# A change to a kernel

A Trainium2 kernel in Tile. Each change is traced through the code before it is run; then its result is given, and at the end why.

## The inputs

From the reference program:

~~~python
D_MODEL = 2048
BATCH = 1
SEQ = 256
DEPTH = 2
N_MIXERS = 2
N_ATTN_LAYERS = (DEPTH + N_MIXERS - 1) // N_MIXERS
N_RNN_LAYERS = DEPTH // N_MIXERS
GRID_W = 64
ROPE_THETA = 10000.0
HEAD_DIM = 128
N_Q_HEADS = D_MODEL // HEAD_DIM
N_KV_HEADS = 4
GQA_GROUP = N_Q_HEADS // N_KV_HEADS
Q_BLOCK = 128
ROPE_AXIS_DIM = HEAD_DIM // 2
ROPE_FREQS = ROPE_AXIS_DIM // 2
QKV_DIM = (N_Q_HEADS + 2 * N_KV_HEADS) * HEAD_DIM
D_RNN = D_MODEL
RNN_BLOCK_W = 256
RNN_BLOCKS = D_RNN // RNN_BLOCK_W
CONV_W = 4
CONV_LEFT = 2
CONV_RIGHT = CONV_W - 1 - CONV_LEFT
LRU_C = 8.0
D_FF = -(-8 * D_MODEL // (3 * 256)) * 256
EPS = 1e-6
kernel_name = "hybrid_axial_gqa_rglru_encoder"
_drawn_inputs = setup_inputs
def setup_inputs(seed: int = 0) -> dict:
    key = jax.random.key(seed)
    ks = jax.random.split(key, 24)
    f32 = jnp.float32
    def nrm(k, shape, fan_in):
        return jax.random.normal(k, shape, f32) * (fan_in ** -0.5)
    def small(k, shape, scale=0.01):
        return jax.random.normal(k, shape, f32) * scale
    u = jax.random.uniform(ks[15], (N_RNN_LAYERS, 2, D_RNN), f32, minval=0.9, maxval=0.999)
    s_lam = u ** (1.0 / LRU_C)
    rnn_lambda = jnp.log(s_lam) - jnp.log1p(-s_lam)
    return {
        "x": jax.random.normal(ks[0], (BATCH, SEQ, D_MODEL), f32),
        "norm_mix": 1.0 + small(ks[1], (DEPTH, D_MODEL), 0.02),
        "norm_ffn": 1.0 + small(ks[2], (DEPTH, D_MODEL), 0.02),
        "attn_w_qkv": nrm(ks[3], (N_ATTN_LAYERS, D_MODEL, QKV_DIM), D_MODEL),
        "attn_q_gain": 1.0 + small(ks[4], (N_ATTN_LAYERS, HEAD_DIM), 0.02),
        "attn_k_gain": 1.0 + small(ks[5], (N_ATTN_LAYERS, HEAD_DIM), 0.02),
        "attn_w_o": nrm(ks[6], (N_ATTN_LAYERS, N_Q_HEADS * HEAD_DIM, D_MODEL), N_Q_HEADS * HEAD_DIM),
        "rnn_w_in": nrm(ks[7], (N_RNN_LAYERS, D_MODEL, 2 * D_RNN), D_MODEL),
        "rnn_conv_w": nrm(ks[8], (N_RNN_LAYERS, CONV_W, D_RNN), CONV_W),
        "rnn_conv_b": small(ks[9], (N_RNN_LAYERS, D_RNN)),
        "rnn_w_a": nrm(ks[10], (N_RNN_LAYERS, 2, RNN_BLOCKS, RNN_BLOCK_W, RNN_BLOCK_W), RNN_BLOCK_W),
        "rnn_b_a": small(ks[11], (N_RNN_LAYERS, 2, D_RNN)),
        "rnn_w_i": nrm(ks[12], (N_RNN_LAYERS, 2, RNN_BLOCKS, RNN_BLOCK_W, RNN_BLOCK_W), RNN_BLOCK_W),
        "rnn_b_i": small(ks[13], (N_RNN_LAYERS, 2, D_RNN)),
        "rnn_lambda": rnn_lambda,
        "rnn_w_out": nrm(ks[14], (N_RNN_LAYERS, D_RNN, D_MODEL), D_RNN),
        "ffn_w_gate": nrm(ks[16], (DEPTH, D_MODEL, D_FF), D_MODEL),
        "ffn_w_up": nrm(ks[17], (DEPTH, D_MODEL, D_FF), D_MODEL),
        "ffn_w_down": nrm(ks[18], (DEPTH, D_FF, D_MODEL), D_FF),
    }
def setup_inputs(seed=0):
    import zlib
    import numpy as np
    out = dict(_drawn_inputs(seed))
    spreads = {}
    factors = {'norm_mix': 3.765,
     'norm_ffn': 2.669,
     'attn_q_gain': 8.0,
     'attn_k_gain': 8.0,
     'rnn_b_a': 44.938,
     'rnn_b_i': 32.626,
     'rnn_conv_b': 3.228}
    for name, (base, spread) in spreads.items():
        noise = np.random.default_rng([zlib.crc32(name.encode()), seed]).standard_normal(out[name].shape)
        drawn = base * np.exp(spread * noise) if base else spread * noise
        out[name] = __import__('jax').numpy.asarray(drawn.astype(out[name].dtype))
    for name, factor in factors.items():
        out[name] = (out[name] * factor).astype(out[name].dtype)
    return out
~~~

## The kernel

This version passes the check below. Parts that the changes do not touch are left out, as marked.

~~~python
from contextlib import ExitStack
from functools import partial
import numpy as np
import concourse.bacc as bacc
import concourse.bass as bass
import concourse.tile as tile
from concourse import mybir
from concourse._compat import with_exitstack
from concourse.bass_utils import run_bass_kernel_spmd
F32 = mybir.dt.float32
F32R = mybir.dt.float32r
AF = mybir.ActivationFunctionType
ALU = mybir.AluOpType
AX = mybir.AxisListType
P = 128
S = 256
D = 2048
KT = D // P
NQ = 16
NKV = 4
GROUP = NQ // NKV
NBLK = 8
# ... lines 23 to 28 stand in the diff
NCOL = D // WIDE
FOUR = WIDE // P
COMMON = {"nsq", "nr", "nrt", "rsq_s", "nj", "ndg", "nrb"}
LOW = {"cb", "xc", "gl"}
EPS = 1e-6
# ... lines 34 to 47 stand in the diff
WHEN_LAST = (5, 9, 13, 17, 19, 20, 21, 24, 24, 25, 26, 27, 33, 39, 39)
# ... lines 49 to 64 stand in the diff
    act, dve, pool, pe, sync = nc.scalar, nc.vector, nc.gpsimd, nc.tensor, nc.sync
    cst = ctx.enter_context(tc.tile_pool(name="cst", bufs=1))
    wp = ctx.enter_context(tc.tile_pool(name="wp", bufs=3))
    xp = ctx.enter_context(tc.tile_pool(name="xp", bufs=16))
    tp = ctx.enter_context(tc.tile_pool(name="tp", bufs=2))
    scope = [tp]
    ps_a = ctx.enter_context(tc.tile_pool(name="ps_a", bufs=4, space=bass.MemoryType.PSUM))
    ps_m = ctx.enter_context(tc.tile_pool(name="ps_m", bufs=4, space=bass.MemoryType.PSUM))
    ffn_scope = ctx.enter_context(ExitStack())
    uid = [0]
    def nm(s):
        uid[0] += 1
        return f"{s}_{uid[0]}"
    def tmp(tag, shape=(P, S), dt=F32, bufs=2):
        pl = tp if tag in COMMON else scope[-2] if tag in LOW else scope[-1]
        return pl.tile(list(shape), dt, tag=tag, name=nm(tag), bufs=bufs)
    newest = {}
    def follow(i, j):
        tc.add_manual_dep(
            i.ins, j.ins.name,
            mybir.DependencyInfo(mybir.DependencyClass.NoSync, mybir.DependencyReason.DATA),
            reason="order",
        )
        return i
    line = {}
    def in_line(eng, i):
        if eng in line:
# ... lines 92 to 95 left out
    def load_half(src, n, pieces=1, then=None, before=None):
        raw = wp.tile([P, HALF, P], F32, tag="raw", name=nm("raw"), bufs=5)
        hi = wp.tile([P, HALF, P], F32R, tag="hi", name=nm("hi"), bufs=5)
        lo = wp.tile([P, HALF, P], F32R, tag="lo", name=nm("lo"), bufs=5)
        newest["load"] = sync.dma_start(out=raw[:, :n, :], in_=src[:, :n, :])
        newest["raw"] = raw
        if then:
            then()
        if before:
            before(raw)
        for i in range(pieces):
            sl = slice(i * n // pieces, (i + 1) * n // pieces)
            newest["tiles"] = hi, lo
            newest["cast"] = in_line("act", act.copy(hi[:, sl, :], raw[:, sl, :]))
            in_line("dve", dve.tensor_tensor(lo[:, sl, :], raw[:, sl, :], hi[:, sl, :].bitcast(F32), ALU.subtract))
        return [(hi[:, i, :], lo[:, i, :]) for i in range(n)]
    def halves(src, kt):
        return [(src[:, a : min(a + HALF, kt), :], min(HALF, kt - a)) for a in range(0, kt, HALF)]
    def wide(name):
        src = w[name]
        return [(src[c, i], HALF) for c in range(src.shape[0]) for i in range(src.shape[1])]
    def pair_plan(steps, together):
        return [(n, (0, 1)) for n in steps[:together]] + [(n, (j,)) for j in range(2) for n in steps[together:]]
    def unit_seven(i):
        return THREE[1:] if i == 0 else THREE
    def unit_plan(i):
        steps = range(KT // 2) if i else FIRST_STEPS
# ... lines 123 to 130 left out
    def ffn_order(l, base):
        units = [wide(f"w_gate{l}"), wide(f"w_up{l}")]
        seq, i = [], 0
        def add(k, cols, forms):
            if k in forms:
                seven_at.append(base + len(seq))
            seq.extend(src[j + k] for src, j in cols)
        for p, n in enumerate(PARTS):
            for _ in range(n // FOUR):
                unit = i // (KT // 2)
                for k, cols in unit_plan(unit):
                    add(k, [(units[j], i) for j in cols], unit_seven(unit))
                i += KT // 2
            down = wide(f"w_down{l}_{p}")
            for c in range(0, len(down), n):
                alone = l == 0 and p == len(PARTS) - 1 and c > 0
                for k, cols in down_plan(n // 2, alone):
# ... lines 148 to 186 stand in the diff
    waiting = []
    def later(delay, fn):
        waiting.append((clock[0] + delay, fn))
    def step():
        clock[0] += 1
        due = [i for i, (t, _) in enumerate(waiting) if t <= clock[0]]
        if due:
            waiting.pop(due[0])[1]()
    def flush():
        while waiting:
# ... lines 197 to 232 stand in the diff
    def square(t):
        return t.rearrange("p c f -> p (c f)")
    coming, ahead = [], []
    def fetch_next():
        if not coming:
            return
        src = order[coming.pop(0) + 1][0]
        t = fp[1].tile([P, HALF, P], F32, tag="sr", name=nm("sr"), bufs=2)
        pool.dma_start(out=t, in_=src)
        pool.dma_start(out=square(t[:, :FOUR, :]), in_=square(src[:, FOUR:, :]), accum_op=ALU.add)
        ahead.append(t)
    def seven_forms():
# ... lines 245 to 249 left out
        xh, xl = (fp[1].tile([P, 3, WIDE], F32R, tag=n, name=nm(n), bufs=1) for n in ("wxh", "wxl"))
# ... lines 251 to 254 left out
        hi, lo = (wp.tile([P, HALF, P], F32R, tag=n, name=nm(n), bufs=5) for n in ("hi", "lo"))
# ... lines 256 to 266 left out
    def x_forms(h0, h1, tag):
        y = fp[0].tile([P, 8, P], F32, tag="tb", name=nm("tb"))
        for i, h in enumerate((h0, h1)):
            o, hi, lo = y[:, 2 * i : 2 * i + 2, :].rearrange("p a t -> p (a t)"), h[:, :S].bitcast(F32), h[:, S:].bitcast(F32)
            dve.tensor_tensor(o, hi, lo, ALU.add)
        for o, a, b in ((4, 1, 3), (5, 0, 4), (6, 0, 1), (7, 2, 5)):
            dve.tensor_tensor(y[:, o, :], y[:, a, :], y[:, b, :], ALU.subtract)
        t = fp[1].tile([P, 2, 4, P], F32R, tag=tag, name=nm(tag), bufs=1)
        act.copy(t[:, 0], y[:, 4:, :])
        dve.tensor_tensor(t[:, 1], y[:, 4:, :], t[:, 0].bitcast(F32), ALU.subtract)
        return [(t[:, 0, i, :], t[:, 1, i, :]) for i in range(4)]
    owed = []
    def settle(n=1):
# ... lines 280 to 286 stand in the diff
            while len(banks[j]) <= a:
                banks[j].append(new_acc())
            return banks[j][a]
        def product(acc, x, wt, last=False):
            for i, (a, b) in enumerate(((x[0], wt[0]), (x[0], wt[1]), (x[1], wt[0]))):
                pe.matmul(acc, a, b, start=id(acc) not in begun, stop=last and i == 2)
                begun.add(id(acc))
            step()
            step()
        def tokens(k, a):
            return [xs[k][:, o + a * P : o + (a + 1) * P] for o in (0, S)]
        seven = [n for n, cols in plan if n in forms]
        for i, (n, cols) in enumerate(plan):
            if n in forms:
# ... lines 301 to 303 left out
                if n == seven[0]:
                    p1, q6, q5, q7 = (ps_m.tile([P, WIDE], F32, tag="pm", name=nm("pm")) for _ in range(4))
# ... lines 306 to 310 left out
                product(q5, s1, t1, last)
                product(q6, s2, t2, last)
                product(bank(0, 1), tokens(2 * n + 1, 1), t4)
                if last:
                    middle(p1, q5, q6, q7)
# ... lines 316 to 321 stand in the diff
                if i:
                    settle()
                hi, lo = (flat(t) for t in newest["tiles"])
                for a in range(2):
                    for k in range(2):
                        product(bank(j, a), tokens(2 * n + k, a), (hi[:, k, :], lo[:, k, :]), end and k == 1)
                if end:
                    done(j, banks[j])
    def merge(p1, q5, q6, q7):
        g, u = (fp[1].tile([P, 2, WIDE], F32, tag=t, name=nm(t), bufs=1) for t in ("fg", "fu"))
        act.copy(g[:, 0, :], p1)
        dve.tensor_tensor(g[:, 1, :], q6, g[:, 0, :], ALU.subtract)
# ... lines 334 to 337 left out
    def three(o, hi, lo, x, start, stop):
        pe.matmul(o, hi, x[:, :S], start=start, stop=False)
        pe.matmul(o, hi, x[:, S:], start=False, stop=False)
        pe.matmul(o, lo, x[:, :S], start=False, stop=stop)
    def sums(acc, wt, xs, k0):
        for k, (hi, lo) in enumerate(wt, k0):
            three(acc, hi, lo, xs[k], k == 0, k == len(xs) - 1)
            step()
    def project_sum(xs):
        bank = new_acc()
        for k0 in range(0, len(xs), HALF):
            sums(bank[:, :S], half(), xs, k0)
        return bank[:, :S], bank[:, S:]
    def project_two(xs, late):
        banks = [new_acc() for _ in range(2)]
        for t in banks:
            sums(t[:, :S], half(), xs, 0)
        rest = [half() for _ in range(2)]
        n = len(xs) - HALF - late
        for t, wt in zip(banks, rest):
            sums(t[:, :S], wt[:n], xs, HALF)
# ... lines 359 to 371 stand in the diff
        return i
    x_tok = cst.tile([P, 2, NCOL, WIDE], F32, tag="x", name="x_tok")
    ident = cst.tile([P, P], F32, tag="ident", name="ident")
    pk = cst.tile([P, PKW], F32, tag="pk", name="pk")
    at = ctx.enter_context(ExitStack())
    ap = at.enter_context(tc.tile_pool(name="ap", bufs=2))
    scope.append(ap)
    xq = [ap.tile([P, 4, S], F32, tag=f"kv{k}", name=f"x{k}", bufs=1) for k in range(KT // 4)]
# ... lines 380 to 391 stand in the diff
    class Norm:
        def __init__(self, gname, gofs, seven=False):
            self.g = (gname, gofs)
            self.seven, self.forms = seven, {}
            self.xs = []
            self.sums = tmp("nsq", (P, 2, NCOL))
        def operand(self, x, wide=False):
            g = col(self.g[0], self.g[1] + len(self.xs))
            t = xp.tile([P, 2 * S], F32R, tag="xg", name=nm("xg"), bufs=16)
            hi, lo = (t[:, o : o + S] for o in (0, S))
            if wide:
                hi, lo = (v.rearrange("p (q t) -> p q t", t=32) for v in (hi, lo))
            i = act.activation(hi, x, AF.Copy, scale=g)
            dve.scalar_tensor_tensor(lo, x, g, hi.bitcast(F32), ALU.mult, ALU.subtract)
            self.xs.append(t)
            return i
        def add(self, c):
            for a in range(2):
                act.activation(tmp("nj", (P, WIDE), mybir.dt.bfloat16, 1), x_tok[:, a, c, :], AF.Square, accum_out=self.sums[:, a, c : c + 1])
            behind = self.finish() if c == NCOL - 1 else None
            for f in turned(x_tok[:, :, c, :], True, behind):
                self.operand(f, True)
            for n in THREE[1:] if self.seven else ():
                if FOUR * c <= 2 * n < FOUR * c + FOUR:
                    self.forms[n] = x_forms(self.xs[2 * n], self.xs[2 * n + 1], f"nf{n}")
        def finish(self):
            ms = tmp("nrt", (P, 2))
# ... lines 419 to 423 left out
        def spread(self):
            dg = tmp("ndg", bufs=1)
            for a in range(2):
                i = dve.tensor_scalar(dg[:, a * P : (a + 1) * P], ident, self.rt[:, a : a + 1], None, ALU.mult)
            def stage():
                pst = ps_m.tile([P, 2 * S], F32, tag="pm", name=nm("pm"))
                for a in range(2):
                    sl = slice(a * P, a * P + P)
                    pe.matmul(pst[:, sl], ones, dg[:, sl], start=True, stop=True)
                self.r = tmp("nrb", bufs=1)
                act.copy(self.r, pst[:, :S])
            later(NORM, stage)
            return i
    def turned(src, both=True, behind=None):
# ... lines 438 to 441 left out
        for q in range(4):
            for i in range(4):
                o, y = f[32 * i : 32 * i + 32, q::4, :, :], b[32 * q : 32 * q + 32, :, i, :]
                y = y.rearrange("p a (k t) -> p a k t", k=FOUR)
                turn = dve.tensor_copy if i % 2 and both else act.copy
# ... lines 447 to 449 left out
        return [f[:, :, k, :] for k in range(FOUR)]
    fp = []
    def open_ffn():
        fp[:] = [ffn_scope.enter_context(tc.tile_pool(name=nm(s), bufs=1)) for s in ("fq", "fp")]
    def rsqrt(v, tag):
        shape = v.shape
        r = tmp(tag, shape)
        t = tmp("rsq_t" if shape[1] == S else "rsq_s", shape)
        table_act(t, v, AF.Ln)
        table_act(r, t, AF.Exp, scale=-0.5)
        dve.tensor_tensor(t, v, r, ALU.mult)
# ... lines 461 to 479 stand in the diff
                g, u = merge(*banks)
                for j, t in enumerate((g, u)):
                    for a in range(2):
                        y = x_tok[:, a, c + j, :]
                        dve.tensor_tensor(y, y, t[:, a, :], ALU.add)
            def done(j, accs):
                for a in range(2):
                    m = 2 if end and c + j == NCOL - 1 else 1
                    for i in range(m):
                        sl = slice(i * WIDE // m, (i + 1) * WIDE // m)
                        y = x_tok[:, a, c + j, sl]
                        dve.tensor_tensor(y, y, accs[a][:, sl], ALU.add)
                        if end:
                            sync.dma_start(out=out[:, a, c + j, sl], in_=y)
                if norm is not None:
                    norm.add(c + j)
# ... lines 496 to 502 left out
    def table_act(*a, **k):
        table_op(act.activation(*a, **k))
# ... lines 505 to 507 left out
    n0 = Norm("norm_mix", 0)
    def load_x(k0, n):
        a = k0 % 4
        sync.dma_start(out=xq[k0 // 4][:, a : a + n, :], in_=w["x"][:, k0 : k0 + n, :])
    def scale_x(i):
        for k in range(2 * i, 2 * i + 2):
# ... lines 514 to 525 stand in the diff
            newest["cast"] = follow(act.activation(o, t, AF.Square, accum_out=msq[:, a, i : i + 1]), newest["cast"])
# ... lines 527 to 675 stand in the diff
        lam = pk[:, PK["lam"] : PK["lam"] + 32]
        e, s, s2, q = (tmp(f"lr{i}", (P, 32), bufs=1) for i in range(4))
        dve.tensor_scalar(s, lam, -1.0, None, ALU.mult)
        dve.tensor_tensor(e, lam, s, ALU.max)
        table_act(e, e, AF.Exp, scale=-1.0)
        dve.tensor_scalar(s2, e, 2.0, None, ALU.add)
        dve.reciprocal(s2, s2)
        dve.tensor_tensor(e, e, s2, ALU.mult)
        dve.tensor_tensor(s2, e, e, ALU.mult)
        dve.tensor_scalar(q, s2, 2.0 / 15.0, 2.0 / 13.0, ALU.mult, ALU.add)
        for d in (11, 9, 7, 5, 3, 1):
            dve.tensor_tensor(q, q, s2, ALU.mult)
            dve.tensor_scalar(q, q, 2.0 / d, None, ALU.add)
        dve.tensor_tensor(q, q, e, ALU.mult)
        dve.scalar_tensor_tensor(q, s, 0.0, q, ALU.max, ALU.add)
# ... lines 691 to 702 stand in the diff
            fetch_next()
        def unit(hid, hid_units, forms, parts, i):
            got = []
            def done(j, accs):
                g, u = got
                for a, acc in enumerate(accs):
                    if j == 0:
                        dve.tensor_tensor(g[:, a, :], acc, g[:, a, :], ALU.add)
                        table_act(g[:, a, :], g[:, a, :], AF.Silu, scale=norm.rt[:, a : a + 1])
                    else:
                        dve.tensor_tensor(u[:, a, :], acc, u[:, a, :], ALU.add)
                        dve.scalar_tensor_tensor(u[:, a, :], u[:, a, :], norm.rt[:, a : a + 1], g[:, a, :], ALU.mult, ALU.mult)
# ... lines 715 to 730 left out
            def split_tiles():
                f = kept["f"][:].rearrange("p q (k t) -> p k q t", k=FOUR)
                h = act_tiles()
                hi, lo = (h[:, :, o : o + S].rearrange("p k (q t) -> p k q t", t=32) for o in (0, S))
# ... lines 735 to 742 left out
        for p, n in enumerate(PARTS):
            hid, units, forms = [], [], {}
# ... lines 745 to 755 left out
    scope.extend([rt.enter_context(tc.tile_pool(name=s, bufs=2)) for s in ("rq", "rp")])
    def conv_branch(ct, accs):
        acc, run = accs
# ... lines 759 to 766 left out
            dve.scalar_tensor_tensor(o, b[:, k : k + S], col("conv_w", KT * k + ct), run, ALU.mult, ALU.add)
        xs = tmp("xs", (P, 2 * S), F32R, bufs=4)
# ... lines 769 to 771 left out
        acc, y = project_sum(nr.xs)
# ... lines 773 to 781 left out
        lo = tmp("glo", (P, 4, P), F32R, bufs=GATE_BUFS)
        hi = tmp("ghi", (P, 4, P), F32R, bufs=GATE_BUFS)
# ... lines 784 to 788 left out
    class Block:
# ... lines 790 to 797 left out
        def gates(self, g):
            b = self.b
            hi, lo = gate_w.pop(4 * b + g)
            pst = ps_m.tile([P, 2 * S], F32, tag="pm", name=nm("pm"))
# ... lines 802 to 808 left out
            for j in range(2):
                bias = col("b_a" if g < 2 else "b_i", (g % 2) * KT + 2 * b + j)
# ... lines 811 to 840 left out
    g_t = sixteen()
    units = [(d, j) for j in range(2) for d in range(2)]
    blk = nxt = None
    for b in range(-1, NBLK):
        blk, nxt = nxt, Block(b + 1) if b + 1 < NBLK else None
        if blk:
            work = [partial(blk.gates, g) for g in range(4)]
            work += [partial(blk.decay, *u) for u in units]
            work += [partial(blk.scan, *u) for u in units]
            work += [blk.gelu] + [partial(blk.finish, j) for j in range(2)]
            when = WHEN_FIRST if not blk.b else WHEN if nxt else WHEN_LAST
            for t, fn in zip(when, work):
                later(t, fn)
        if nxt:
            accs = (project_sum(nr.xs) for _ in range(2)) if blk else project_two(nr.xs, FOUR)
            nxt.xcs = [conv_branch(2 * b + 2 + i, t) for i, t in enumerate(accs)]
            if not blk:
                for g in range(GATE_BUFS):
                    load_gates(g)
# ... lines 860 to 871 stand in the diff
    return np.ascontiguousarray(a.reshape(k // P, P, n // P, P).transpose(2, 1, 0, 3))
def _mixed(a):
# ... lines 874 to 881 stand in the diff
def _consts():
    f = np.float32
    nf = P // 4
    freqs = f(10000.0) ** (-np.arange(nf, dtype=f) / f(nf))
    p = np.array(AXES)
    t = np.arange(S)
    axis, half, fr = p // 64, (p % 64) // 32, freqs[p % 32]
# ... lines 889 to 902 stand in the diff
        1,
    )
# ... lines 905 to 919 stand in the diff
    }
    gates = np.concatenate([inp["rnn_w_a"][0], inp["rnn_w_i"][0]], 0)
    gates = gates.reshape(4, NBLK, 2, P, 2, P).transpose(1, 3, 0, 2, 4, 5)
    arr["w_gates"] = np.ascontiguousarray(gates).reshape(NBLK, P, 16, P)
    for l in range(2):
        arr[f"w_gate{l}"] = _wide(inp["ffn_w_gate"][l])
        arr[f"w_up{l}"] = _wide(inp["ffn_w_up"][l])
        r0 = 0
        for p, n in enumerate(PARTS):
            part = inp["ffn_w_down"][l][r0 * P : (r0 + n) * P]
            arr[f"w_down{l}_{p}"] = _wide(part)
# ... lines 931 to 940 left out
~~~

## The check

Each version is built for the chip and then run in the instruction-level simulator with its race detector on. The run must end, and the outputs must be finite and agree with the reference within bounds. A version can fail by a data race, a semaphore race, a deadlock, NaN or inf, wrong values, a read of memory that it has not written, or a refusal by the build. The simulator fills memory that was never written with NaN and refuses most reads of bytes that still belong to an earlier tile. Tile gives a tile its slot at its first write; tiles of one tag take their slots in the order in which the code first writes them, while other ready work may be reordered; a deadlock over slots is found when the kernel is built. The race detector takes semaphore waits and drains, with what follows from them, as order. Queue order serves between TensorE's matmuls and transposes, except in the row-tile case below; on another engine it does not order a compute instruction's write after an earlier compute instruction's read, whatever the distance. It also counts as data races, when nothing orders them, two engines on one PSUM bank and 32-partition quadrant, reads included; two matmuls from different row tiles of one tiling mode into one bank and quadrant; and two Pool instructions in which different Q7 cores both read or both write the same 16 partitions, the cores being counted from each operand's start partition. A wait on an engine's compute instruction covers its earlier compute instructions. Most reads of SBUF or PSUM bytes last written under another tensor's name are refused, padding included.

## Change 1, to the kernel above

~~~diff
--- before.py
+++ after.py
@@ -23,6 +23,7 @@
 DFF = 5632
 PARTS = [12, 16, 16]
 THREE, TWO, SHORT = (1, 3, 5), (2, 5), 6
+READY = 6
 FIRST_STEPS = (0, 1, 2, 4, 3, 6, 5, 7)
 HALF = 8
 WIDE = 512
@@ -34,14 +35,14 @@
 LRU_C = 8.0
 GRID_W = 64
 WARM = 10
-FIRST = 22
 NORM = 20
-KEYS = (29, 31, 35, 41)
-VALUE = 21
-FIRST_HEAD = (17, 22, 16, 10)
-USUAL = (17, 22, 15, 7)
-LATE = ((17, 22, 15, 12), (10, 23, 15, 13), (7, 16, 16, 9))
-OPERAND = 8
+FIRST = 6
+KEY_SCALE = 20
+KEY_TURN = (36, 44)
+TURN_Q = (20, 40)
+SCORES = (30, 38, 62, 70)
+TURN_P = 16
+VALUES = (62, 94)
 GATE_BUFS = 4
 WHEN = (18, 25, 32, 39, 42, 46, 50, 54, 58, 60, 62, 64, 66, 70, 74)
 WHEN_FIRST = (24, 30, 36, 42) + WHEN[4:]
@@ -49,16 +50,14 @@
 PK = {}
 _o = 0
 for _n, _w in (
-    ("norm_mix", 32), ("gains", 2), ("norm_ffn", 32), ("conv_w", 64), ("conv_b", 16),
+    ("norm_mix", 32), ("norm_ffn", 32), ("conv_w", 64), ("conv_b", 16),
     ("b_a", 32), ("b_i", 32), ("lam", 32),
 ):
     PK[_n] = _o
     _o += _w
 PKW = _o
-PK0 = 34
+PK0 = 32
 AXES = [64 * a + 32 * h + f for h in range(2) for a in range(2) for f in range(32)]
-KEY_TILES = [[(2 * i + k, j) for j in range(NKV) for k in range(2)] for i in range(KT // 2 - 2)]
-KEY_TILES += [[(KT - 4 + k, j + h) for h in range(2) for k in range(4)] for j in (0, 2)]
 @with_exitstack
 def trunk(ctx, tc, w, out):
     nc = tc.nc
@@ -148,39 +147,45 @@
                     add(k, [(down, c + n // 2 * j) for j in cols], down_seven(n // 2, alone))
         ffn_ends.append(base + len(seq))
         return seq
-    order = [(w["w_k"][i], HALF) for i in range(len(KEY_TILES))]
-    order += sum((halves(w["w_qv"][h % 20], KT) for h in range(NQ, NQ + 20)), [])
-    order += wide("w_o")
+    def groups(name, *cols):
+        t = wide(name)
+        return [t[KT // 2 * c + i] for i, c in cols]
+    steps = range(KT // 2)
+    order = groups("w_qkv", *((i, c) for i in steps for c in range(2)))
+    order += groups("w_qkv", *((i, c) for c in range(2, 2 + NQ // FOUR) for i in steps))
+    order += groups("w_o", *((i, c) for i, cols in pair_plan(steps, READY) for c in cols))
+    order += groups("w_o", *((i, c) for c in (2, 3) for i in steps))
     order += ffn_order(0, len(order))
     for b in range(-1, NBLK):
         xin = range(2 * b + 2, 2 * b + 4) if b + 1 < NBLK else []
         yin = range(KT + 2 * b, KT + 2 * b + 2) if b >= 0 else []
         both = [halves(w["w_in"][c], KT) for c in (*xin, *yin)]
         order += [t[i] for i in range(2) for t in both] if b < 0 else sum(both, [])
-    order += wide("w_out")
+    order += groups("w_out", *((i, c) for i, cols in pair_plan(steps, READY) for c in cols))
+    order += groups("w_out", *((i, c) for c in (2, 3) for i in steps))
     order += ffn_order(1, len(order))
     taken = [0]
     def half():
         n = taken[0]
         taken[0] += 1
+        i, v = divmod(n, 2)
         if n == 0:
             load_x(0, 2)
             scale_x(0)
-            return load_half(*order[n], 4, partial(load_x, 2, 2))
-        if n == 1:
-            scale_x(1)
-            return load_half(*order[n], 2)
-        if n < KT // 2:
-            if n % 2 == 0:
-                load_x(2 * n, 4)
-            if n < KT // 2 - 1:
-                scale_x(n)
-        if n == KT // 2 - 2:
-            scale_x(n + 1)
-            load_tables()
-        if n == KT // 2 + 2:
+            return load_half(*order[n], 2, partial(load_x, 2, 2))
+        if n < KT:
+            if v == 1 and i % 2 and i + 1 < KT // 2:
+                load_x(2 * i + 2, 4)
+            if v == 0:
+                scale_x(i)
+            if n == 5:
+                load_tables()
+            if n in (12, 14):
+                load_tokens(n // 2 - 6)
+        if n == KT:
             tiles = load_half(*order[n])
-            token_squares(1)
+            for a in range(2):
+                token_squares(a)
             return tiles
         return load_half(*order[n])
     clock = [0]
@@ -197,36 +202,22 @@
             waiting.pop(0)[1]()
     def new_acc():
         return ps_a.tile([P, 2 * S], F32, tag="acc", name=nm("acc"))
-    def blocks(acc, wt, xs, k0, total=KT):
-        for i in range(0, len(wt), 2):
-            for j in (0, 1):
-                k = k0 + i + j
-                for part in (j, 1 - j):
-                    w, o, x = wt[i + j][part], acc[:, S:] if part else acc, xs[k][:, :S] if part else xs[k]
-                    pe.matmul(o, w, x, start=(k == 0 and not part), stop=(k == total - 1 and not part))
-                step()
-    def project(xs, ready=()):
-        acc = new_acc()
-        for k0 in range(0, len(xs), HALF):
-            blocks(acc, ready.pop(0) if ready else half(), xs, k0, len(xs))
-        return acc
-    def project_tokens(xs, ready=0, close=None):
+    def token_half(accs, xs, k0):
+        half()
+        hi, lo = (flat(t) for t in newest["tiles"])
+        end = k0 + 2 == KT
+        for k, a in ((0, 0), (1, 0), (0, 1), (1, 1)) if end else ((0, 0), (0, 1), (1, 0), (1, 1)):
+            xh, xl = (xs[k0 + k][:, o + a * P : o + (a + 1) * P] for o in (0, S))
+            for n, (x, wt) in enumerate(((xh, hi), (xh, lo), (xl, hi))):
+                pe.matmul(
+                    accs[a], x, wt[:, k, :], start=(k0 + k == 0 and n == 0), stop=(end and k == 1 and n == 2)
+                )
+            step()
+            step()
+    def project_tokens(xs):
         accs = [new_acc() for _ in range(2)]
         for k0 in range(0, len(xs), 2):
-            if close is not None and k0 == ready:
-                flush()
-                close()
-            half()
-            hi, lo = (t.rearrange("p (k c) f -> p k (c f)", k=2) for t in newest["tiles"])
-            end = k0 + 2 == len(xs)
-            for k, a in ((0, 0), (1, 0), (0, 1), (1, 1)) if end else ((0, 0), (0, 1), (1, 0), (1, 1)):
-                xh, xl = (xs[k0 + k][:, o + a * P : o + (a + 1) * P] for o in (0, S))
-                for n, (x, wt) in enumerate(((xh, hi), (xh, lo), (xl, hi))):
-                    pe.matmul(
-                        accs[a], x, wt[:, k, :], start=(k0 + k == 0 and n == 0), stop=(end and k == 1 and n == 2)
-                    )
-                step()
-                step()
+            token_half(accs, xs, k0)
         return accs
     def flat(t):
         return t.rearrange("p (k c) f -> p k (c f)", k=2)
@@ -280,7 +271,7 @@
         while owed and n:
             owed.pop(0)()
             n -= 1
-    def project_pair(xs, forms, plan, middle, done):
+    def project_pair(xs, forms, plan, middle, done, ready=None):
         banks = [[], []]
         begun = set()
         def bank(j, a):
@@ -316,6 +307,9 @@
                 continue
             if len(cols) == 1:
                 settle(-1)
+                if ready:
+                    ready()
+                    ready = None
             end = n == plan[-1][0]
             for j in cols:
                 half()
@@ -359,13 +353,6 @@
         for t, wt in zip(banks, rest):
             sums(t[:, :S], wt[n:], xs, HALF + n)
             yield t[:, :S], t[:, S:]
-    def evac(acc, tag, after=None):
-        t = tmp(tag, bufs=3 if tag == "hy" else 2)
-        i = act.copy(t, acc[:, S:])
-        if after is not None:
-            newest["cast"] = follow(i, after)
-        dve.tensor_tensor(t, acc[:, :S], t, ALU.add)
-        return t
     def split(dst, src):
         i = dve.tensor_copy(dst[:, :S], src)
         dve.tensor_tensor(dst[:, S:], src, dst[:, :S].bitcast(F32), ALU.subtract)
@@ -380,12 +367,12 @@
     x_sb = [xq[k // 4][:, k % 4, :] for k in range(KT)]
     cn = ap.tile([P, 2 * S], F32, tag="cn", name="cn", bufs=1)
     ones = cst.tile([P, P], F32, tag="ones", name="ones")
+    gn = ap.tile([P, 2, P], F32, tag="gn", name="gn", bufs=1)
     act.dma_start(out=pk[:, :PK0], in_=w["pk"][:, :PK0])
     pool.memset(ones, 1.0)
     idle = ps_m.tile([P, P], F32, tag="pm", name=nm("pm"))
     for i in range(WARM):
         pe.matmul(idle, ones, ones, start=True, stop=True)
-    rope_c, rope_s = cn[:, :S], cn[:, S : 2 * S]
     def col(name, i):
         o = PK[name] + i
         return pk[:, o : o + 1]
@@ -461,19 +448,15 @@
         dve.scalar_tensor_tensor(t, t, -0.5, r, ALU.mult, ALU.mult)
         dve.scalar_tensor_tensor(r, t, 1.5, r, ALU.add, ALU.mult)
         return r
-    def output(xs, norm=None, end=False, ready=0, close=None):
-        for c in range(NCOL):
-            accs = project_tokens(xs, ready, None if c else close)
+    def output(xs, norm, ready):
+        def done(c, accs):
             for a, acc in enumerate(accs):
-                n = 2 if end and c == NCOL - 1 else 1
-                for i in range(n):
-                    sl = slice(i * WIDE // n, (i + 1) * WIDE // n)
-                    y = x_tok[:, a, c, sl]
-                    dve.tensor_tensor(y, y, acc[:, sl], ALU.add)
-                    if end:
-                        sync.dma_start(out=out[:, a, c, sl], in_=y)
-            if norm is not None:
-                norm.add(c)
+                y = x_tok[:, a, c, :]
+                dve.tensor_tensor(y, y, acc, ALU.add)
+            norm.add(c)
+        project_pair(xs, {}, pair_plan(range(KT // 2), READY), None, done, ready)
+        for c in (2, 3):
+            done(c, project_tokens(xs))
     def down(n, xs, forms, norm=None, end=False):
         for c in (0, 2):
             def middle(*banks):
@@ -514,12 +497,12 @@
             j = n0.operand(x_sb[k])
             if i:
                 follow(j, newest["cast"])
-    eb = ap.tile([P, S], F32, tag="eb", name="eb", bufs=1)
     ebt = ap.tile([P, 2], F32, tag="ebt", name="ebt", bufs=1)
     msq = ap.tile([P, 2, 2], F32, tag="msq", name="msq", bufs=1)
-    gq = ap.tile([P, 1], F32, tag="gq", name="gq", bufs=1)
-    rope = []
+    tabs = [ap.tile([P, 2, 2, P], F32, tag=f"rope{k}", name=f"rope{k}", bufs=1) for k in range(2)]
     r_t = []
+    def load_tokens(a):
+        follow(sync.dma_start(out=x_tok[:, a], in_=w["xt"][:, a]), newest["load"])
     def token_squares(a):
         for i in range(2):
             t, o = (v.rearrange("p c f -> p (c f)") for v in (x_tok[:, a, 2 * i : 2 * i + 2, :], xq[2 * a + i]))
@@ -527,149 +510,139 @@
     def load_tables():
         sync.dma_start(out=cn, in_=w["cn"][:, : 2 * S])
         sync.dma_start(out=ident, in_=w["cn"][:, 2 * S :])
-        dve.tensor_scalar(gq, col("gains", 0), float(P) ** -0.5, None, ALU.mult)
-        tabs = [ap.tile([P, S], F32, tag=f"rope{k}", name=f"rope{k}", bufs=1) for k in range(2)]
-        for t, src in zip(tabs, (rope_c, rope_s)):
-            act.activation(t, src, AF.Copy, scale=gq)
-        for src in (rope_c, rope_s):
-            act.activation(src, src, AF.Copy, scale=col("gains", 1))
-        rope.extend([tabs, (rope_c, rope_s)])
+        sync.dma_start(out=gn, in_=w["gn"])
+        act.mul(gn[:, 0, :], gn[:, 0, :], float(P) ** -0.5)
+        for i, t in enumerate(tabs):
+            g = gn[:, i : i + 1, :].broadcast_to([P, 4, P])
+            dve.tensor_tensor(t[:].rearrange("p s a f -> p (s a) f"), cn[:].rearrange("p (s f) -> p s f", s=4), g, ALU.mult)
     def first_rms():
         ms = tmp("ms0", (P, 2), bufs=1)
         dve.tensor_tensor(ms, msq[:, :, 0], msq[:, :, 1], ALU.add)
         dve.tensor_scalar(ebt, ms, EPS / D, EPS * EPS, ALU.mult, ALU.add)
-        dg = eb
-        for a in range(2):
-            dve.tensor_scalar(dg[:, a * P : (a + 1) * P], ident, ebt[:, a : a + 1], None, ALU.mult)
         dve.tensor_scalar(ms, ms, 1.0 / D, EPS, ALU.mult, ALU.add)
         r_t.append(rsqrt(ms, "rt0"))
-        keys_values()
-        pst = ps_m.tile([P, 2 * S], F32, tag="pm", name=nm("pm"))
+    def heads(t):
+        return t.rearrange("p (h f) -> p h f", h=FOUR)
+    def squares(accs):
+        ms = tmp("hms", (P, 2, FOUR))
+        for a, acc in enumerate(accs):
+            for h in range(FOUR):
+                act.activation(tmp("hj", (P, P), mybir.dt.bfloat16, 1), heads(acc)[:, h, :], AF.Square, accum_out=ms[:, a, h : h + 1])
+        return ms
+    def rope(accs, tab):
+        q = tmp("hq", (P, 2, WIDE))
+        for a, acc in enumerate(accs):
+            t = tmp("hb", (P, FOUR, 2, P // 2))
+            c = tab[:, 0, a : a + 1, :].broadcast_to([P, FOUR, P])
+            s = tab[:, 1, a : a + 1, :].broadcast_to([P, FOUR, P]).rearrange("p h (i f) -> p h i f", i=2)
+            dve.tensor_tensor(heads(q[:, a, :]), heads(acc), c, ALU.mult)
+            dve.tensor_tensor(t[:, :, ::-1, :], acc.rearrange("p (h i f) -> p h i f", h=FOUR, i=2), s, ALU.mult)
+            dve.tensor_tensor(q[:, a, :], q[:, a, :], t[:].rearrange("p h i f -> p (h i f)"), ALU.add)
+        return q
+    def head_rms(ms):
+        v = tmp("hv", (P, 2, FOUR))
         for a in range(2):
-            sl = slice(a * P, a * P + P)
-            pe.matmul(pst[:, sl], ones, dg[:, sl], start=True, stop=True)
-        act.copy(eb, pst[:, :S])
-    k_acc = [new_acc() for _ in range(NKV)]
-    for chunk in KEY_TILES:
-        wt = half()
-        for i in range(0, HALF, 2):
-            blocks(k_acc[chunk[i][1]], wt[i : i + 2], n0.xs, chunk[i][0])
+            dve.tensor_scalar(v[:, a, :], ms[:, a, :], 1.0 / P, ebt[:, a : a + 1], ALU.mult, ALU.add)
+        return rsqrt(v, "hf")
+    def turn_heads(src, i, dst):
+        pst = ps_m.tile([P, 2, S], F32, tag="pm", name=nm("pm"))
+        for h in range(2):
+            for a in range(2):
+                o = (2 * i + h) * P
+                pe.transpose(pst[:, h, a * P : (a + 1) * P], src[:, a, o : o + P], ident)
+        act.copy(dst[:, 0], pst)
+        dve.tensor_tensor(dst[:, 1], pst, dst[:, 0].bitcast(F32), ALU.subtract)
+    kT, vt = [], []
+    def keys(accs):
+        ms = squares(accs)
+        k = rope(accs, tabs[1])
+        def scale():
+            f = head_rms(ms)
+            y = k[:].rearrange("p a (h f) -> p a h f", h=FOUR)
+            for a in range(2):
+                dve.tensor_tensor(y[:, a], y[:, a], f[:, a, :].rearrange("p (h o) -> p h o", o=1).broadcast_to([P, FOUR, P]), ALU.mult)
+        later(KEY_SCALE, scale)
+        for i in range(2):
+            t = ap.tile([P, 2, 2, S], F32R, tag=f"kv{i}", name=f"kv{i}", bufs=1)
+            kT.extend((t[:, 0, h, :], t[:, 1, h, :]) for h in range(2))
+            later(KEY_TURN[i], partial(turn_heads, k, i, t))
+    def values(accs):
+        vt.extend(ap.tile([P, 2, WIDE], F32R, tag=f"kv{i}", name=f"kv{i}", bufs=1) for i in (2, 3))
+        for a, acc in enumerate(accs):
+            r = r_t[0][:, a : a + 1]
+            act.activation(vt[0][:, a, :], acc, AF.Copy, scale=r)
+            dve.scalar_tensor_tensor(vt[1][:, a, :], acc, r, vt[0][:, a, :].bitcast(F32), ALU.mult, ALU.subtract)
+    kv = [[new_acc() for _ in range(2)], [ps_m.tile([P, WIDE], F32, tag="pm", name=nm("pm")) for _ in range(2)]]
+    for k0 in range(0, KT, 2):
+        for accs in kv:
+            token_half(accs, n0.xs, k0)
+            if k0 == KT - 2 and accs is kv[0]:
+                keys(accs)
     later(FIRST, first_rms)
-    def rope_sum(y, tabs, dst, eng=pool):
-        c, s = tabs
-        b = tmp("hb")
-        for i in range(2):
-            j = 1 - i
-            eng.tensor_tensor(b[64 * j : 64 * j + 64], y[64 * i : 64 * i + 64], s[64 * i : 64 * i + 64], ALU.mult)
-        eng.tensor_tensor(dst, y, c, ALU.mult)
-        eng.tensor_tensor(dst, dst, b, ALU.add)
-    def key(h, acc):
-        y = evac(acc, "hy", newest["cast"])
-        sq = tmp("hsq" if h < 2 else "hq")
-        act.activation(sq, y, AF.Square)
-        pair = tmp("pr", (P, 2, S)) if h % 2 == 0 else None
-        kf.extend([pair[:, i, :] for i in range(2)] if pair is not None else [])
-        rope_sum(y, rope[1], kf[h], dve if h < 2 else pool)
-        def stage():
-            pst = ps_m.tile([P, 2 * S], F32, tag="pm", name=nm("pm"))
-            pe.matmul(pst[:, :S], ones, sq, start=True, stop=True)
-            v = tmp("fg")
-            dve.scalar_tensor_tensor(v, pst[:, :S], 1.0 / P, eb, ALU.mult, ALU.add)
-            dve.tensor_tensor(kf[h], kf[h], rsqrt(v, "fu"), ALU.mult)
-            split(kT[h], kf[h])
-        later(KEYS[h], stage)
-    kf = []
-    kT, vt = [], []
-    def keys_values():
-        for h in range(NKV):
-            kv = ap.tile([P, 2, 2 * S], F32R, tag=f"kv{h}", name=f"kv{h}", bufs=1)
-            kT.append(kv[:, 0, :])
-            vt.append(kv[:, 1, :].rearrange("p (a b d) -> p a b d", a=2, b=2))
-    first_value = [half() for _ in range(2)]
-    follow(sync.dma_start(out=x_tok, in_=w["xt"]), newest["load"])
-    for h in range(NKV):
-        if h == 2:
-            token_squares(0)
-        key(h, k_acc[h])
-    def value(h, acc):
-        t = evac(acc, "hy")
-        def stage():
-            pst = ps_m.tile([P, 2 * S], F32, tag="pm", name=nm("pm"))
+    later(FIRST + 1, partial(values, kv[1]))
+    def attend(g, accs):
+        ms = squares(accs)
+        q = rope(accs, tabs[0])
+        f = head_rms(ms)
+        dst = o_t[g]
+        pT = {}
+        qs = {}
+        def turn_q(i):
+            qs[i] = tmp("qs", (P, 2, 2, S), F32R)
+            turn_heads(q, i, qs[i])
+        def scores(h):
+            sc = ps_m.tile([P, 2, S], F32, tag="pm", name=nm("pm"))
+            qt, kt = qs[h // 2], kT[g]
             for a in range(2):
-                pe.transpose(pst[:, a * P : (a + 1) * P], t[:, a * P : (a + 1) * P], ident)
-            for a in range(2):
-                src, r = pst[:, a * P : (a + 1) * P], r_t[0][:, a : a + 1]
-                act.activation(vt[h][:, 0, a, :], src, AF.Copy, scale=r)
-                dve.scalar_tensor_tensor(vt[h][:, 1, a, :], src, r, vt[h][:, 0, a, :].bitcast(F32), ALU.mult, ALU.subtract)
-        later(VALUE, stage)
-    for h in range(NKV):
-        value(h, project(n0.xs, first_value))
-    sync.dma_start(out=pk[:, PK0:], in_=w["pk"][:, PK0:])
-    def attend(h, acc, dst):
-        late = h >= NQ - 1
-        eng = dve if late else pool
-        d_sum, d_sc, d_turn, d_val = LATE[h - NQ] if h >= NQ - 3 else USUAL if h else FIRST_HEAD
-        g = h // GROUP
-        y = evac(acc, "hy")
-        q = tmp("hq")
-        rope_sum(y, rope[0], q, eng)
-        qs = tmp("qs", (P, 2 * S), F32R)
-        def operand():
-            i = split(qs, q)
-            if "mx" in newest:
-                follow(i, newest["mx"])
-        ms = tmp("ms", (P, 2))
-        def sums():
-            yt = ps_m.tile([P, 2, P], F32, tag="pm", name=nm("pm"))
-            for a in range(2):
-                pe.transpose(yt[:, a, :], y[:, a * P : (a + 1) * P], ident)
-            for a in range(2):
-                act.activation(yt[:, a, :], yt[:, a, :], AF.Square, accum_out=ms[:, a : a + 1])
-        def scores():
-            sc = ps_m.tile([P, 2, S], F32, tag="pm", name=nm("pm"))
-            for a in range(2):
-                three(sc[:, a, :], qs[:, a * P : (a + 1) * P], qs[:, S + a * P : S + (a + 1) * P], kT[g], True, True)
-            v = tmp("hv2", (P, 2))
-            dve.scalar_tensor_tensor(v, ms, 1.0 / P, ebt, ALU.mult, ALU.add)
-            f = rsqrt(v, "hf2")
+                hi, lo = (qt[:, i, h % 2, a * P : (a + 1) * P] for i in range(2))
+                for n, (x, y) in enumerate(((hi, kt[0]), (hi, kt[1]), (lo, kt[0]))):
+                    pe.matmul(sc[:, a, :], x, y, start=n == 0, stop=n == 2)
             mx = tmp("mx", (P, 2))
             dve.tensor_reduce(mx, sc, AX.X, ALU.max, negate=True)
-            newest["mx"] = dve.tensor_tensor(mx, mx, f, ALU.mult)
+            dve.tensor_tensor(mx, mx, f[:, :, h], ALU.mult)
             pr = tmp("pr", (P, 2, S))
             sm = tmp("sm", (P, 2))
             for a in range(2):
                 o = slice(a, a + 1)
-                table_act(pr[:, a, :], sc[:, a, :], AF.Exp, bias=mx[:, o], scale=f[:, o], accum_out=sm[:, o])
+                table_act(pr[:, a, :], sc[:, a, :], AF.Exp, bias=mx[:, o], scale=f[:, a, h : h + 1], accum_out=sm[:, o])
             rs = tmp("rs", (P, 2))
             dve.reciprocal(rs, sm)
             for a in range(2):
-                eng.tensor_scalar(pr[:, a, :], pr[:, a, :], rs[:, a : a + 1], 1.0, ALU.mult, ALU.mult)
+                pool.tensor_scalar(pr[:, a, :], pr[:, a, :], rs[:, a : a + 1], 1.0, ALU.mult, ALU.mult)
             def turn():
                 pt = ps_m.tile([P, 2, S], F32, tag="pm", name=nm("pm"))
                 for b in range(2):
                     for a in range(2):
                         pe.transpose(pt[:, b, a * P : (a + 1) * P], pr[:, a, b * P : (b + 1) * P], ident)
-                pT = [tmp(f"pT{b}", (P, 2 * S), F32R) for b in range(2)]
+                p = pT[h] = tmp("pT", (P, 2, 2, S), F32R)
+                act.copy(p[:, 0], pt)
+                dve.tensor_tensor(p[:, 1], pt, p[:, 0].bitcast(F32), ALU.subtract)
+            later(TURN_P, turn)
+        def weigh(i):
+            po = ps_m.tile([P, 2, S], F32, tag="pm", name=nm("pm"))
+            for h in range(2):
+                p = pT.pop(2 * i + h)
                 for b in range(2):
-                    act.copy(pT[b][:, :S], pt[:, b, :])
-                    dve.tensor_tensor(pT[b][:, S:], pt[:, b, :], pT[b][:, :S].bitcast(F32), ALU.subtract)
-                def values():
-                    po = ps_m.tile([P, 2 * S], F32, tag="pm", name=nm("pm"))
-                    for b in range(2):
-                        three(po[:, :S], vt[g][:, 0, b, :], vt[g][:, 1, b, :], pT[b], b == 0, b == 1)
-                    split(dst, po[:, :S])
-                later(d_val, values)
-            later(d_turn, turn)
-        later(OPERAND, operand)
-        later(d_sum, sums)
-        later(d_sc, scores)
+                    hi, lo = (t[:, b, g * P : (g + 1) * P] for t in vt)
+                    for n, (x, y) in enumerate(((hi, p[:, 0, b]), (hi, p[:, 1, b]), (lo, p[:, 0, b]))):
+                        pe.matmul(po[:, h, :], x, y, start=b == 0 and n == 0, stop=b == 1 and n == 2)
+            hi, lo = (dst[:, 2 * i : 2 * i + 2, o : o + S] for o in (0, S))
+            act.copy(hi, po)
+            dve.tensor_tensor(lo, po, hi.bitcast(F32), ALU.subtract)
+        for i in range(2):
+            later(TURN_Q[i], partial(turn_q, i))
+        for h in range(FOUR):
+            later(SCORES[h], partial(scores, h))
+        for i in range(2):
+            later(VALUES[i], partial(weigh, i))
     def act_tiles():
         return xp.tile([P, FOUR, 2 * S], F32R, tag="act", name=nm("act"), bufs=4)
     def sixteen():
         return [t[:, i, :] for t in (act_tiles() for _ in range(KT // FOUR)) for i in range(FOUR)]
-    o_t = sixteen()
-    for h in range(NQ):
-        attend(h, project(n0.xs), o_t[h])
+    o_t = [act_tiles() for _ in range(KT // FOUR)]
+    for g in range(NKV):
+        attend(g, project_tokens(n0.xs))
+    sync.dma_start(out=pk[:, PK0:], in_=w["pk"][:, PK0:])
     cs = cst.tile([P, 32], F32, tag="cs", name="cs")
     ncs = cst.tile([P, 32], F32, tag="ncs", name="ncs")
     def decay_constants():
@@ -691,12 +664,13 @@
         dve.tensor_scalar(cs, q, LRU_C, None, ALU.mult)
         dve.tensor_scalar(ncs, q, -LRU_C, None, ALU.mult)
     def end_attention():
+        flush()
         decay_constants()
         at.close()
         scope.pop()
         open_ffn()
     nf = Norm("norm_ffn", 0, True)
-    output(o_t, nf, ready=KT - 2, close=end_attention)
+    output([t[:, i, :] for t in o_t for i in range(FOUR)], nf, end_attention)
     def ffn(norm, nxt):
         coming[:] = [k for k in seven_at if taken[0] <= k < ffn_ends[taken[0] > ffn_ends[0]]]
         for _ in range(2):
@@ -860,12 +834,13 @@
         if blk:
             blk.ys = [gelu_branch(2 * b + i) for i in range(2)]
     def end_recurrence():
+        flush()
         rt.close()
         del scope[-2:]
         ln_exp_tables()
         open_ffn()
     nf = Norm("norm_ffn", KT, True)
-    output(g_t, nf, ready=KT - 2, close=end_recurrence)
+    output(g_t, nf, end_recurrence)
     ffn(nf, None)
 def _tiles(a):
     k, n = a.shape
@@ -874,8 +849,10 @@
     n = a.shape[-1]
     return a.reshape(-1, n // WIDE, FOUR, 4, 32).swapaxes(2, 3).reshape(-1, n // WIDE, WIDE)
 def _wide(a):
+    return _groups(_mixed(a).reshape(a.shape))
+def _groups(a):
     k, n = a.shape
-    a = _mixed(a).reshape(k // P // 2, 2, P, n // WIDE, WIDE).transpose(3, 0, 2, 1, 4)
+    a = a.reshape(k // P // 2, 2, P, n // WIDE, WIDE).transpose(3, 0, 2, 1, 4)
     return np.ascontiguousarray(a).reshape(n // WIDE, k // P // 2, P, HALF, P)
 def _feat(a):
     return a.reshape(-1, P).T
@@ -889,14 +866,15 @@
     pos = np.where(axis[:, None] == 0, (t // GRID_W)[None, :], (t % GRID_W)[None, :]).astype(f)
     ang = pos * fr[:, None]
     sgn = np.where(half == 0, f(1.0), f(-1.0))[:, None]
+    def by_token(a):
+        return a.T.reshape(2, P, P).transpose(1, 0, 2).reshape(P, S)
     eye = np.eye(P, dtype=f)
-    return np.ascontiguousarray(np.concatenate([np.cos(ang), np.sin(ang) * sgn, eye], 1).astype(f))
+    return np.ascontiguousarray(np.concatenate([by_token(np.cos(ang)), by_token(np.sin(ang) * sgn), eye], 1).astype(f))
 def kernel(**inp):
     inp = {k: np.asarray(v) for k, v in inp.items()}
     pk = np.concatenate(
         [
-            _feat(inp["norm_mix"]), np.stack([inp["attn_q_gain"][0], inp["attn_k_gain"][0]], 1)[AXES],
-            _feat(inp["norm_ffn"]), _feat(inp["rnn_conv_w"][0]),
+            _feat(inp["norm_mix"]), _feat(inp["norm_ffn"]), _feat(inp["rnn_conv_w"][0]),
             _feat(inp["rnn_conv_b"][0]), _feat(inp["rnn_b_a"][0]), _feat(inp["rnn_b_i"][0]),
             _feat(inp["rnn_lambda"][0]),
         ],
@@ -905,15 +883,14 @@
     w_qkv = inp["attn_w_qkv"][0]
     heads = np.arange((NQ + NKV) * P).reshape(-1, P)[:, AXES].reshape(-1)
     w_qk, w_v = w_qkv[:, heads], w_qkv[:, (NQ + NKV) * P :]
-    w_k = w_qk[:, NQ * P :].reshape(KT, P, NKV, P)
-    w_k = np.ascontiguousarray(np.stack([np.stack([w_k[k, :, j] for k, j in c], 1) for c in KEY_TILES]))
+    gains = np.stack([inp["attn_q_gain"][0], inp["attn_k_gain"][0]])[:, AXES]
     arr = {
         "x": np.ascontiguousarray(inp["x"][0].reshape(S, KT, P).transpose(2, 1, 0)),
         "xt": np.ascontiguousarray(_mixed(inp["x"][0]).reshape(2, P, NCOL, WIDE).transpose(1, 0, 2, 3)),
         "pk": np.ascontiguousarray(pk),
         "cn": _consts(),
-        "w_qv": _tiles(np.concatenate([w_qk[:, : NQ * P], w_v], 1)),
-        "w_k": w_k,
+        "gn": np.ascontiguousarray(np.broadcast_to(gains, (P, 2, P))),
+        "w_qkv": _groups(np.concatenate([w_qk[:, NQ * P :], w_v, w_qk[:, : NQ * P]], 1)),
         "w_o": _wide(inp["attn_w_o"][0]),
         "w_in": _tiles(inp["rnn_w_in"][0]),
         "w_out": _wide(inp["rnn_w_out"][0]),
~~~

### Trace

**Step 1. Hunks in diff order.**
- Constants: `READY`, `FIRST`, `KEY_SCALE`, `KEY_TURN`, `TURN_Q`, `SCORES`, `TURN_P`, `VALUES`; `PK` loses `gains`, `PK0` = 32.
- `order` and `half()`: one `w_qkv` tensor, K/V interleaved, then Q groups; `w_o` and `w_out` in pair order; new times for x, table and token loads.
- `blocks`, `project`, `evac` go; `token_half` arrives (`hi`/`lo` tiles, two accumulators). `project_pair` gains `ready`.
- New tile `gn`; `rope0/1` become [P,2,2,P]; `eb`, `gq` go.
- `output` uses `project_pair`, then `project_tokens` for columns 2 and 3.
- Attention is token-major: `hms`, `hj`, `hq`, `hb`, `hv`, `hf`, `qs`, `pT`, `kv0..3`, PSUM `acc` and `pm`.
- `flush()` enters both end callbacks. Host: `_groups`, `by_token`, `gn`.

**Step 2. Load order.** `half()` n=0 loads k 0,1, scales them, then loads 2,3. n=2 scales 2,3. n=3 (i=1, v=1) loads 4..7; n=4 scales 4,5; n=7 loads 8..11; n=11 loads 12..15; n=14 scales 14,15. Each scale follows its load. `order` starts (i, c=0), (i, c=1): K, then V, matching `for accs in kv`. The host concatenates K 512, V 512, Q 2048, so there are six groups and c = 2..5 are Q. The `_groups` inner shape is 2 × 512 = 8 × 128, which `flat` undoes.

**Step 3. Are `kv` slots overwritten while xq is live?** `xq` holds tags `kv0..3`, bufs=1. `keys` calls `ap.tile(... tag="kv0")` before `token_squares` writes `xq` at n=16. A slot is taken at first write. With c the clock at `keys`: n=16 comes at c+8, `first_rms` at c+14, `values` (first write of kv2/kv3) at c+15, key turns at c+36 and c+44. All `xq` accesses come earlier in the code, so tag order holds. Every one of these tiles is 4 KiB.

**Step 4. Initialisation.** `first_rms` reads `msq`, whose four columns `token_squares(0)` and `(1)` write at n=16. `x_tok[:, a]` is loaded at n=12 and 14. `ebt` exists from c+14; `scale` reads it at c+20 and `attend(0)` at c+72. `ident` is loaded at n=5. `pk[:, :32]` covers `norm_mix`; the rest of `pk` is loaded after the last `attend`, before `decay_constants` and `nf.operand`.

**Step 5. PSUM.** `kv[0]` takes two `acc` banks, `kv[1]` two of four `pm` banks. `idle` is done by then, and the next `pm` users come after `values` in code. Each accumulator has its own bank, with `start` only at k=0, n=0. In `scores` and `weigh` two groups share a bank, but the first finishes before the second starts. The Trainium skill's PSUM page says a first matmul clears the written bits, not the data; the finished half keeps its sums.

**Step 6. Timers in a middle group.** From `attend` at T: turn_q 20, 40; scores 30, 38, 62, 70; turns about 46, 54, 78, 86; weigh 62, 94. The next group comes at T+64. At 62, `scores(2)` and `weigh(0)` tie, one runs a step later, and that turn moves to at most 79. At T+94, the old `weigh(1)` meets the new `scores(0)`; list order runs `weigh(1)` first. `pT` (2 slots): turns 0, 1, weigh 0, turns 2, 3, weigh 1, in code order. `qs[0]` is last read at 38 and rewritten at 84; `qs[1]` at 70 and 104. `pr` slots are free once turns 0 and 1 are written, before scores 2. `hq` and `hf` reuse two groups later. No cycle is visible.

**Step 7. Does `output` read heads too early?** With READY=6, steps n=0..5 read k 0..11. Group 2's `weigh(1)` falls 30 steps into `output`, while k=8 is read at 64. Group 3 finishes by about 94; `ready` flushes after 96 steps, before n=6 reads k=12. In recurrence k=14,15 are read at n=7, after the flush; the last timer is 39. `ready` also precedes every `done`, so `open_ffn` runs before `norm.add`. `order` repeats the same `pair_plan`.

**Step 8. `project_pair` without forms.** `seven` is empty and only used inside `if n in forms`. It holds four `acc` banks, exactly the pool. The final gelu timer is 33, one step into `output`. The body of `gelu_branch` is left out.

**Step 9. Rope values.** `by_token` gives (token, a, feature), cosine then sine, so `s=4` is (cos0, cos1, sin0, sin1), matching `(s a)`. Gains are permuted by `AXES` like the weights. The old code wrote `b[64*j]` from `y[64*i] * s[64*i]`, gain and sign from the source half; the new `t[:, :, ::-1, :]` does the same. The query gain gets 128^-0.5 once. Is the reversed output legal? It needs element steps (128, -64, 1), all within the row and covering the tile. The skill's SBUF page records a backwards step on VectorE reads as measured; it does not say how the builder slices `::-1`, so this stays a risk. Each tensor operation has at most one PSUM input.

**Step 10. Attention algebra.** `ebt` = EPS·sum/D + EPS² equals EPS divided by r², so raw projections normalise correctly. K receives `f` at `scale` before the turns; Q's factor enters `mx` and the exponent's scale. V gets r. `sc` is [query, key]; `pt[:, b, a]` is key block b against query block a; `po` is [feature, query], written to head 4g+2i+h. GQA mapping holds, and `_wide` is unchanged in value.

**Step 11. Space in bytes.** cst about 18,624; wp 61,440; xp 65,536; tp about 3,500. ap: kv 16,384, cn 2,048, gn 1,024, rope 4,096, hq 8,192, hb 4,096, hj 256, qs 8,192, pr 4,096, pT 8,192, small tiles about 1,000: 57,576. Sum about 206,700 against about 208 KiB, a margin of roughly 6 KiB. `tb` is taken from `fp[0]` in the printed use, after `at.close()`.

**Step 12. Forecast.** No fault was found. The riskiest access is the reversed write in `rope`, closed by the full read `t[:].rearrange("p h i f -> p (h i f)")` of bytes both halves wrote; the builder's handling of the slice and the tight space are the residual doubts. The `kv` tag reuse closes on `later(FIRST + 1, partial(values, kv[1]))` coming after the n=16 squares. The version should pass.

Verdict before the run: it passes the check (chance of passing: 77 in 100).

### Result

The version passed the check. It also gave the right result on a Trainium2 chip.

## Why change 1 passed

A near version read memory that it had not written, or went out of bounds:

~~~text
RuntimeError: Attempt to read data for sbuf tensor ebt_103 (id: 16) accessed memory that's uninitialized
~~~

From that version to this one:

~~~diff
--- before.py
+++ after.py
@@ -38,6 +38,6 @@
 NORM = 20
 FIRST = 6
-KEY_SCALE = 12
-KEY_TURN = (22, 26)
+KEY_SCALE = 20
+KEY_TURN = (36, 44)
 TURN_Q = (20, 40)
 SCORES = (30, 38, 62, 70)
~~~

The tight spot is the first read of `ebt`, in `head_rms`, called by the callback `scale`. `keys` runs at clock c, after the last K half. The last V half adds 8 steps, so `later(FIRST, first_rms)` is registered at c+8 and, with `FIRST = 6`, runs at c+14. With `KEY_SCALE = 20`, `later(KEY_SCALE, scale)` runs at c+20, and the writer `dve.tensor_scalar(ebt, ms, EPS / D, EPS * EPS, ALU.mult, ALU.add)` comes first in program order.

In the near version `KEY_SCALE = 12` put `scale` at c+12, two steps before `first_rms`. Tile orders accesses as the code issues them, so no dependency could make that read wait for a later write. The message names `ebt_103` as uninitialized; that `head_rms` inside `scale` is the reader follows from these clocks, since its next call, in `attend(0)`, comes only at c+72. The key turns at 22 and 26 were already past c+14, so moving them to 36 and 44 does not cure this read. Both versions turn the keys after `scale`.

The deciding rule comes from the code and the message: a callback's place on the step clock is its program order, so the write must have the earlier due time.

The trace in hindsight. The forecast was right. Step 4 decided it: "`ebt` exists from c+14; `scale` reads it at c+20". Both clocks recount correctly. Step 12 ranked the reversed write in `rope` as riskiest, not this order with its 6-step margin. The pass settles the doubts on the builder's handling of `::-1` and on space, and the chip run gave right values with the reversed output. Step 8 on `gelu_branch` rested partly on left-out lines.

To carry over. When work is deferred by step counts registered at different points, convert every delay to one common clock and check that the callback that first writes a tile comes due before the first callback that reads it.
